# A change to a kernel

A Trainium2 kernel in raw Bass. Each change is traced through the code before it is run; then its result is given, and at the end why.

## The inputs

From the reference program:

~~~python
D_MODEL = 1024
BATCH = 1
SEQ = 256
DEPTH = 2
MEM_LEN = 256
CONV_DIM = 512
CONV_WIDTH = 3
MLA_HEADS = 8
QK_NOPE_DIM = 64
QK_ROPE_DIM = 32
V_HEAD_DIM = 64
Q_RANK = 384
KV_RANK = 256
ROPE_BASE = 10000.0
Q_BLOCK = 128
XATTN_HEADS = 4
XATTN_HEAD_DIM = D_MODEL // XATTN_HEADS
N_EXPERTS = 64
TOP_K = 8
N_GROUPS = 8
TOPK_GROUPS = 4
EXPERT_DIM = 256
SHARED_DIM = 256
ROUTE_SCALE = 2.5
LN_EPS = 1e-5
RMS_EPS = 1e-6
DEEPNORM_ALPHA = (2 * DEPTH) ** 0.25
DEEPNORM_BETA = (8 * DEPTH) ** -0.25
IN_SPLIT_SIZES = (CONV_DIM, CONV_DIM, CONV_DIM, Q_RANK, KV_RANK, QK_ROPE_DIM, D_MODEL, D_MODEL)
IN_DIM = 3 * CONV_DIM + Q_RANK + KV_RANK + QK_ROPE_DIM + 2 * D_MODEL
kernel_name = 'hybrid_conv_mla_memxattn_moe_deepnorm'
~~~

The reference program's inputs, by name, type and shape:

~~~text
x: float32 [1, 256, 1024]
mem: float32 [1, 256, 1024]
positions: int32 [1, 256]
w_in: float32 [2, 1024, 4256]
w_conv: float32 [2, 3, 1, 512]
w_conv_out: float32 [2, 512, 1024]
q_norm: float32 [2, 384]
w_uq: float32 [2, 384, 768]
kv_norm: float32 [2, 256]
w_uk: float32 [2, 256, 512]
w_uv: float32 [2, 256, 512]
w_attn_out: float32 [2, 512, 1024]
w_mix_out: float32 [2, 1024, 1024]
ln1_g: float32 [2, 1024]
ln1_b: float32 [2, 1024]
w_xq: float32 [2, 1024, 1024]
w_xk: float32 [2, 1024, 1024]
w_xv: float32 [2, 1024, 1024]
w_xo: float32 [2, 1024, 1024]
ln2_g: float32 [2, 1024]
ln2_b: float32 [2, 1024]
w_router: float32 [2, 1024, 64]
router_bias: float32 [2, 64]
w_gate: float32 [2, 64, 1024, 256]
w_up: float32 [2, 64, 1024, 256]
w_down: float32 [2, 64, 256, 1024]
ws_gate: float32 [2, 1024, 256]
ws_up: float32 [2, 1024, 256]
ws_down: float32 [2, 256, 1024]
ln3_g: float32 [2, 1024]
ln3_b: float32 [2, 1024]
~~~

## The kernel

This version passes the check below. Parts that the changes do not touch are left out, as marked.

~~~python
from contextlib import ExitStack
import numpy as np
import concourse.bass as bass
from concourse import mybir
ALU = mybir.AluOpType
ACT = mybir.ActivationFunctionType
AX_X = mybir.AxisListType.X
F32 = mybir.dt.float32
F32R = mybir.dt.float32r
I32 = mybir.dt.int32
P = 128
D_MODEL = 1024
SEQ = 256
DEPTH = 2
MEM_LEN = 256
# ... lines 16 to 22 left out
V_DIM = 64
# ... lines 24 to 27 left out
X_DIM = D_MODEL // X_HEADS
# ... lines 29 to 36 left out
ALPHA = (2 * DEPTH) ** 0.25
MLA_SCALE = QK ** -0.5
X_SCALE = X_DIM ** -0.5
TT = SEQ // P
KC = D_MODEL // P
BANK = 512
# ... lines 43 to 54 stand in the diff
FAR = 1e4
TAKEN = 3e30
# ... lines 57 to 67 left out
WORK = 4
# ... lines 69 to 73 left out
SETUP_USES = 1
# ... lines 75 to 79 left out
LOADS = ["xk0", "cq", "ckv_uv", "c", "h", "b", "uq_uk", "ga0", "ga1", "gb0", "gb1", "conv_out", "attn_out",
         "mix0", "mix1", "xk1", "xq0", "xq1", "xv0", "xv1", "xo0", "xo1", "shared", "down_router"]
DENSE_USES = len(LOADS) // RING
# ... lines 83 to 86 left out
PAR_LN = PAR_CONV + CONV_WIDTH * (CONV_DIM // P)
PAR_BIAS = PAR_LN + 6 * KC
N_PAR = PAR_BIAS + EXPERTS
SMALL_LOADS = 1 + 3 * DEPTH
N_ROWS = DEPTH * PAR_LN
NORM_LOADS = 7
def build_trunk(nc, x, mem, positions, w_in, w_conv, w_conv_out, q_norm, w_uq, kv_norm, w_uk, w_uv,
                w_attn_out, w_mix_out, ln1_g, ln1_b, w_xq, w_xk, w_xv, w_xo, ln2_g, ln2_b,
                w_router, router_bias, w_gate, w_up, w_down, ws_gate, ws_up, ws_down, ln3_g, ln3_b, out):
    with ExitStack() as ctx:
        def sb(name, shape, dt=F32):
            return ctx.enter_context(nc.sbuf_tensor(name, shape, dt))
        def sem(name):
            return ctx.enter_context(nc.semaphore(name))
        ring = sb("ring", [P, RING, SLOT])
        memT = sb("memT", [P, KC, MEM_LEN])
# ... lines 103 to 106 left out
        ident = sb("ident", [P, P])
# ... lines 108 to 136 left out
        with (nc.sbuf_tensor("X", [P, TT, D_MODEL], F32) as X, nc.sbuf_tensor("XT", [P, KC, SEQ], F32) as XT,
              nc.sbuf_tensor("arena", [P, 20 * 1024], F32) as arena):
# ... lines 139 to 147 left out
        K = 1024
# ... lines 149 to 157 left out
        gb = view(0, 2, D_MODEL)
        XN = view(16 * K, TT, D_MODEL)
# ... lines 160 to 187 left out
        sharedT = view(5 * K + 512, 2, SEQ)
        shared_act = view(2 * K + 512, 2, SEQ)
# ... lines 190 to 211 left out
        mem_sb = view(0, TT, D_MODEL)
        ang = view(2 * K, 8, TT * HALF_ROPE)
        par_rows = view(4 * K, P)
        work = [ctx.enter_context(nc.psum_tensor(f"work{b}", [P, BANK], F32)) for b in range(WORK)]
# ... lines 216 to 222 stand in the diff
        consts_ready = sem("consts_ready")
# ... lines 224 to 228 left out
        rows_filled = sem("rows_filled")
        shared_act_ready = sem("shared_act_ready")
        slot_loaded = [sem(f"slot_loaded{s}") for s in range(UNITS + 1)]
        filled = [sem(f"filled{b}") for b in range(WORK)]
        taken = [sem(f"taken{b}") for b in range(WORK)]
# ... lines 234 to 249 left out
        norm_ready = [sem("norm_ready_0"), sem("norm_ready_1")]
        ln_loaded = sem("ln_loaded")
        ln_applied = sem("ln_applied")
        first_applied = sem("first_applied")
        layer_done = sem("layer_done")
# ... lines 255 to 258 left out
        shared_down = sem("shared_down")
        sel_ready = sem("sel_ready")
        sel_gate_ready = sem("sel_gate_ready")
        gate_up_done = sem("gate_up_done")
# ... lines 263 to 271 left out
        gather_ready = [sem("gather_ready_a"), sem("gather_ready_b")]
        down_filled = [sem("down_filled_0"), sem("down_filled_1")]
# ... lines 274 to 277 left out
        out_stored = sem("out_stored")
        def alone(eng, s, value):
            eng.wait_ge(s, value)
            eng.sem_inc(passed, 1)
        def ordered(eng, s):
# ... lines 283 to 287 left out
            def tell(ins, semaphore, value):
                last[0] = (semaphore, value)
                return ins.then_inc(semaphore, 1)
            def take(ins, l, stage, i=0):
                b, k = job(stage, i)
                return tell(ins, taken[b], l * BANK_USES[b] + k)
# ... lines 294 to 302 left out
        def wait_filled(eng, l, stage, i=0):
            b, n = job(stage, i)
            eng.wait_ge(filled[b], l * BANK_USES[b] + n)
            return work[b]
        def wait_taken(eng, l, stage, count=None, first=0):
            last = {}
            for i in range(first, JOBS[stage] if count is None else first + count):
                b, n = job(stage, i)
# ... lines 311 to 329 stand in the diff
            return ring[:, slot, at:at + k * n].rearrange("p (k n) -> p k n", k=k)
# ... lines 331 to 336 left out
        block = ctx.enter_context(nc.Block())
# ... lines 338 to 344 stand in the diff
                          "gb0": (IN_GB, BANK), "gb1": (IN_GB + BANK, BANK)}
# ... lines 346 to 348 left out
            def sources(name, l, s):
                if name in by_feature or name[:-1] in square:
                    if name in by_feature:
                        at, n = by_feature[name]
                        w = layer_of(w_in, l)
                    else:
                        at, n = BANK * int(name[-1]), BANK
                        w = layer_of(square[name[:-1]], l)
                    v = w[:, at:at + n].rearrange("(p k) n -> p k n", k=KC)
                    dst = chunks(s, KC, n)
                    return [(dst[:, 0:4], v[:, 0:4]), (dst[:, 4:8], v[:, 4:8])]
                if name == "ckv_uv":
                    n = KV_RANK + ROPE
                    return [(chunks(s, KC, n), layer_of(w_in, l)[:, IN_KV:IN_KV + n].rearrange("(p k) n -> p k n", k=KC)),
                            (chunks(s, 2, 512, KC * n), layer_of(w_uv, l).rearrange("(k p) n -> p k n", p=P))]
                if name == "uq_uk":
                    n = HEADS * QK
                    return [(chunks(s, 3, n), layer_of(w_uq, l).rearrange("(k p) n -> p k n", p=P)),
                            (chunks(s, 2, 512, 3 * n), layer_of(w_uk, l).rearrange("(k p) n -> p k n", p=P))]
                if name in ("conv_out", "attn_out"):
                    w = layer_of(w_conv_out if name == "conv_out" else w_attn_out, l)
                    v = w.rearrange("(k p) n -> p k n", p=P)
                    dst = chunks(s, 4, D_MODEL)
                    return [(dst[:, 0:2], v[:, 0:2]), (dst[:, 2:4], v[:, 2:4])]
                if name in ("mix0", "mix1", "xo0", "xo1"):
                    at = BANK * int(name[-1])
                    w = layer_of(w_mix_out if name[:3] == "mix" else w_xo, l)
                    v = w[:, at:at + BANK].rearrange("(k p) n -> p k n", p=P)
                    dst = chunks(s, KC, BANK)
                    return [(dst[:, 0:4], v[:, 0:4]), (dst[:, 4:8], v[:, 4:8])]
                if name == "shared":
                    return [(chunks(s, KC, EXPERT_DIM), layer_of(ws_gate, l).rearrange("(p k) n -> p k n", k=KC)),
                            (chunks(s, KC, EXPERT_DIM, SLOT // 2), layer_of(ws_up, l).rearrange("(p k) n -> p k n", k=KC))]
                assert name == "down_router"
                return [(chunks(s, 2, D_MODEL), layer_of(ws_down, l).rearrange("(k p) n -> p k n", p=P)),
                        (chunks(s, KC, EXPERTS, 2 * D_MODEL), layer_of(w_router, l).rearrange("(p k) n -> p k n", k=KC))]
# ... lines 385 to 398 left out
            def load_ln(l, g, b, which):
                sp.wait_ge(ln_applied, l * 3 + which + 1)
                for j, w in ((0, g), (1, b)):
                    sp.dma_start(gb[:, j, :], w[bass.ds(l, 1)].rearrange("o d -> (o d)").partition_broadcast(P)
                                 ).then_inc(ln_loaded, 16)
# ... lines 404 to 422 stand in the diff
                for n, name in enumerate(LOADS):
                    s = n % RING
                    if n < RING:
                        wait_unit_read(UNITS * RING_USES + s, base * BODY_PAIRS, base * (2 * BODY_PAIRS))
                    else:
# ... lines 428 to 446 stand in the diff
                        else:
                            dst = dst.rearrange("p (k n) -> p k n", k=KC)
                            src = (e_gate, e_up)[i][bass.ds(pair_first + part, 1)].rearrange("o p k f -> (o p) k f")
                        sp.dma_start(dst, src).then_inc(slot_loaded[u], 16)
# ... lines 451 to 499 stand in the diff
            tell(pool.memset(bodies[:, :], 0), consts_ready, 1)
            step(pool.memset(ident[:, :], 0.0))
# ... lines 502 to 509 left out
            tell(pool.affine_select(out=ident[:, :], in_=ident[:, :], compare_op=ALU.not_equal, fill=1.0,
# ... lines 511 to 516 stand in the diff
            pool.dma_start(par_all[:, :, PAR_BIAS:], router_bias.partition_broadcast(P)).then_inc(norm_loaded, 16)
            restart()
            pool.sem_inc(ln_applied, 1)
            def inverse_root(dst, src, ready):
                pool.tensor_tensor(dst, src, minus_half[:, :], ALU.pow).then_inc(ready, 1)
            for l in range(DEPTH):
# ... lines 523 to 532 left out
                for c in (0, 2):
                    m = mask[:, c * P:(c + 1) * P]
                    ins = pool.affine_select(out=m, in_=m, compare_op=ALU.is_ge, fill=MASKED,
                                             base=0, pattern=[[-1, P]], channel_multiplier=1)
# ... lines 537 to 543 left out
                def apply_norm(which, t):
# ... lines 545 to 549 left out
                    ins = pool.tensor_tensor(X[:, t, :], X[:, t, :], gb[:, 1, :], ALU.add)
# ... lines 551 to 571 left out
        def _(pe):
# ... lines 573 to 591 left out
            def wait_load(uses, name):
                n = LOADS.index(name)
                pe.wait_ge(slot_loaded[n % RING], snap(pe, (uses + (n // RING + 1)) * 32))
                return n % RING
# ... lines 596 to 601 left out
            def wait_job(l, stage, i):
                bank, n = job(stage, i)
                if n > seen.get(bank, -1):
                    pe.wait_ge(taken[bank], l * BANK_USES[bank] + n)
                    seen[bank] = n
            def in_order(l, stage):
                def arrived(k):
# ... lines 609 to 611 left out
            def tile_arrives(l, stage, t):
                def arrived(k):
                    if k % (KC // 2) == 0:
                        wait_job(l, stage, 2 * t + k * 2 // KC)
# ... lines 616 to 634 stand in the diff
                for i in range(4):
# ... lines 636 to 641 left out
            def transpose_tile(l, stage, norms, t):
                for half in range(2):
                    pe.wait_ge(norm_ready[half], l * 6 + (2 * norms + t + 1))
# ... lines 645 to 656 left out
            def by_feature(l, stage, i, src, weights, at=0, arrived=None):
                w = open_job(l, stage, i)
                k = weights.shape[1]
                for m in range(2):
                    cols = slice(at + m * P, at + (m + 1) * P)
                    mm = accumulate(w[:, m * SEQ:(m + 1) * SEQ], [(weights[:, c, cols], src[:, c, :]) for c in range(k)],
                                    arrived)
                close_job(mm, stage, i)
                return mm
            more, start = pe.alloc_register("pe_rounds"), pe.alloc_register("pe_start")
            done = 0
            for l in range(DEPTH):
# ... lines 669 to 677 stand in the diff
                    by_token(l, "cq", t, t, XT, chunks(s, KC, Q_RANK), Q_RANK, arrived=in_order(l, "xT0"))
                s = wait_load(uses, "ckv_uv")
                for t in range(TT):
                    by_token(l, "ckv", t, t, XT, chunks(s, KC, KV_RANK + ROPE), KV_RANK + ROPE)
                for name in ("c", "h"):
                    s = wait_load(uses, name)
# ... lines 684 to 693 left out
                s = wait_load(uses, "b")
                for i in range(2):
                    by_feature(l, "b", i, XT, chunks(s, KC, BANK), i * 2 * P)
                s = wait_load(uses, "uq_uk")
# ... lines 698 to 812 left out
                for i in range(4):
                    s = wait_load(uses, f"xo{i % 2}")
                    by_token(l, "xo", i, i // 2, xoT, chunks(s, KC, BANK), BANK,
                             arrived=in_order(l, "xoT") if i == 0 else first_tile if i == 3 else None)
                s = wait_load(uses, "down_router")
                w_down_sb = chunks(s, 2, D_MODEL)
# ... lines 819 to 824 left out
                slot = wait_load(uses, "shared")
                def share(t, w, part):
                    weights = chunks(slot, KC, EXPERT_DIM, (part // 2) * SLOT // 2)
                    cols = slice((part % 2) * P, (part % 2 + 1) * P)
                    return accumulate(w[:, part * P:(part + 1) * P],
                                      [(weights[:, c, cols], XT[:, c, t * P:(t + 1) * P]) for c in range(KC)])
# ... lines 831 to 835 left out
                share(0, w, 2)
                close_job(route(1), "router")
                close_job(share(0, w, 3), "shared", 0)
                w = open_job(l, "shared", 1)
# ... lines 840 to 860 stand in the diff
                        src = sel[:, :, :, t, :].rearrange("p k e s -> p (k e) s")
                        for part in (x_hi, x_lo):
                            mm = pe.matmul(dst[:, :, t, :], part[:, t, c * P:(c + 1) * P], src,
                                           start=(part is x_hi), stop=(part is x_lo))
                    mm.then_inc(gather_filled[c % 2], 1)
# ... lines 866 to 870 left out
                for b in range(WORK):
                    last = SETUP_USES + max(n for n in range(n_jobs) if n % WORK == b) // WORK + 1
                    if last > seen.get(b, -1):
                        pe.wait_ge(taken[b], l * BANK_USES[b] + last)
                        seen[b] = last
                before = snap(pe, base * 2 + l)
                pe.wait_ge(ident_r_ready, 1)
# ... lines 878 to 890 stand in the diff
                pe.wait_ge(gated_ready, before + 1)
# ... lines 892 to 905 left out
                def scatter_straight(b, k, pairs):
                    for half in range(2):
                        pe.wait_ge(hi_ready[half], pairs)
                        pe.wait_ge(lo_ready[half], pairs)
                    scatter(b, k, ((0, 0), (1, 0), (2, 1), (3, 1))).then_inc(straight_done, 1)
# ... lines 911 to 929 stand in the diff
                                arrived.append(wait_unit(3 * q + 1))
                            if k == 0:
                                pe.wait_ge(gather_ready[c % 2], (batch + b) * (KC // 2) + (c // 2 + 1))
                            for e in range(2):
# ... lines 934 to 938 left out
                                rows = slice(e * TT * SLOTS, (e + 1) * TT * SLOTS)
                                mm = pe.matmul(work[0][rows, :],
                                               gathered_pair(b, c, k)[:, rows],
# ... lines 942 to 948 stand in the diff
                        if k == 0:
                            pe.wait_ge(sel_ready, batch + (b + 2))
                        pe.wait_ge(gather_ready[1], (batch + (b + 1)) * (KC // 2) + k)
                        gather(2 * k, 3)
                        pe.wait_ge(hid_ready, pairs + (q + 1))
# ... lines 954 to 960 stand in the diff
                        for half in range(2):
                            w = work[1 + half]
# ... lines 963 to 968 left out
                            mm.then_inc(down_filled[half], 1)
                        if k == 2:
                            pe.wait_ge(sel_gate_ready, batch + (b + 2))
# ... lines 972 to 984 stand in the diff
                    pe.reg_mov(start, 0)
                    alone(pe, routing_ready, l + 1)
# ... lines 987 to 990 left out
                for half in range(2):
                    pe.wait_ge(gather_ready[half], (done * 2 + (l + 1)) * (KC // 2))
        @block.scalar
        def _(act):
            step, tell, take, settle, restart = ordered(act, act_order)
            act.dma_start(pos_i[:, :], positions.rearrange("o (t p) -> p (o t)", p=P),
                           allow_slow_non_contiguous=True).then_inc(small_loaded, 16)
            for at, w in ((PAR_Q, q_norm), (PAR_KV, kv_norm), (PAR_CONV, w_conv.rearrange("l w o d -> l (w o d)"))):
                v = w.rearrange("l (c p) -> l c p", p=P)
# ... lines 1000 to 1005 stand in the diff
                           scale=0.5).then_inc(sines_ready, 1)
# ... lines 1007 to 1044 left out
            for l in range(DEPTH):
# ... lines 1046 to 1125 left out
                def round_input(t):
                    act.copy(by_chunk(x_hi, t), in_chunks(X, t)).then_inc(x_hi_ready, 1)
# ... lines 1128 to 1136 left out
                for t in range(TT):
                    if t == 1:
                        act.wait_ge(ln_applied, l * 3 + 3)
                        round_input(1)
                    w = wait_filled(act, l, "shared", t)
                    act.activation(shared_act[:, :, t * P:(t + 1) * P], w[:, 0:2 * P].rearrange("p (m t) -> p m t", m=2),
                                   ACT.Silu).then_inc(shared_act_ready, 1)
                def take_gather(b, c, bank, count):
                    act.wait_ge(gather_filled[0], count)
                    act.copy(gathered(b, c), work[bank][:, :].rearrange("p (k n) -> p k n", k=BATCH)
                             ).then_inc(gather_ready[0], 1)
                def take_gated(count):
                    act.wait_ge(gated_filled, count)
# ... lines 1150 to 1156 stand in the diff
                act.wait_ge(slot_gate_ready, before + 1)
                act.reg_mov(more, 1)
                with act.Fori(0, more) as r:
                    with act.Fori(0, BODIES) as i:
                        pairs = act.snap((base + r * BODIES + i) * BODY_PAIRS)
                        halves = act.snap((base + r * BODIES + i) * (2 * BODY_PAIRS))
                        batch = act.snap((base + r * BODIES + i) * 2 + l)
                        for q in range(BODY_PAIRS):
                            b, k = q // BATCH, q % BATCH
                            act.wait_ge(gate_up_done, halves + 2 * (BODY_PAIRS + q + 1))
# ... lines 1167 to 1169 left out
                            act.activation(hid, work[0][:, 0:EXPERT_DIM], ACT.Silu).then_inc(silu_ready, 1)
                            take_gather(1 - b, 2 * k, 3, (batch + (b + 1)) * (KC // 2) + (k + 1))
                            for half in range(2):
                                act.wait_ge(down_filled[half], pairs + (q + 1 + BODY_PAIRS * half))
# ... lines 1174 to 1183 left out
        def _(dve):
            step, tell, take, settle, restart = ordered(dve, dve_order)
# ... lines 1186 to 1192 stand in the diff
            dve.wait_ge(ident_ready, 1)
# ... lines 1194 to 1199 stand in the diff
            step(dve.tensor_copy(par_all[:, :, 0:PAR_LN], moe_sum[0][:, 0:N_ROWS].rearrange("p (l n) -> p l n", l=DEPTH)))
            then(dve.tensor_copy(pos_f, pos_i[:, :]))
# ... lines 1202 to 1210 left out
            for src, dst, c in ((0, 2, c1), (2, 4, c2), (4, 5, c3)):
                then(dve.scalar_tensor_tensor(out=ang[:, dst, :], in0=ang[:, 1, :], scalar=-c, in1=ang[:, src, :],
                                              op0=ALU.mult, op1=ALU.add))
            dve.tensor_scalar(ang[:, 3, :], ang[:, 5, :], 3.1415925, -3.1415925, ALU.min, ALU.max
                              ).then_inc(angles_ready, 1)
# ... lines 1216 to 1226 stand in the diff
                def shift(t):
# ... lines 1228 to 1231 left out
                for t in range(TT):
                    for half in range(2):
                        if between and t == 1 and half == 1:
                            between()
                        cols = slice(half * BANK, (half + 1) * BANK)
# ... lines 1237 to 1263 left out
                for half in range(2):
                    cols = slice(half * BANK, (half + 1) * BANK)
# ... lines 1266 to 1271 left out
                tell(dve.scalar_tensor_tensor(out=X[:, 0, :], in0=centred, scalar=ln_rstd[:, 0:1],
                                              in1=gb[:, 1, :], op0=ALU.mult, op1=ALU.add), layer_done, 1)
                for half in range(2):
                    cols = slice(half * BANK, (half + 1) * BANK)
# ... lines 1276 to 1282 stand in the diff
                    for c in range(2):
# ... lines 1284 to 1301 left out
            for l in range(DEPTH):
                base = done
# ... lines 1304 to 1452 left out
                then(dve.tensor_tensor(biased, score, bias, ALU.add))
                for t in range(TT):
# ... lines 1455 to 1461 stand in the diff
                    own = gs.unsqueeze(2).to_broadcast([P, GROUPS, GROUPS])
                    rows = slice(t * GROUPS, (t + 1) * GROUPS)
# ... lines 1464 to 1475 left out
                    step(dve.match_replace(marked[:, t, :], top8[:, t, :], masked[:, t, :], TAKEN))
# ... lines 1477 to 1490 stand in the diff
                then(dve.tensor_scalar(gate_sum[:, :], gate_sum[:, :], ROUTE_SCALE / ALPHA, None, ALU.mult))
                gates_t = gates[:, :, :].rearrange("p e t -> p t e")
                pos_t = pos[:, :, :].rearrange("p e t -> p t e")
# ... lines 1494 to 1500 stand in the diff
                                       w[:, 0:TT * EXPERTS].rearrange("p (t e) -> p t e", t=TT), ALU.add))
# ... lines 1502 to 1517 left out
                def take_gated(b, count):
                    dve.wait_ge(gated_ready, count)
                    dve.tensor_scalar(selT[:, b, :, :], gated, 0.0, None, ALU.is_gt).then_inc(selT_ready, 1)
                    dve.tensor_reduce(slot_gate[:, b, :], gated, AX_X, ALU.add).then_inc(slot_gate_ready, 1)
                def take_gather(b, c, bank, count):
                    dve.wait_ge(gather_filled[1], count)
                    dve.tensor_copy(gathered(b, c), work[bank][:, :].rearrange("p (k n) -> p k n", k=BATCH)
                                    ).then_inc(gather_ready[1], 1)
                settle()
                before = snap(dve, base * 2 + l)
# ... lines 1528 to 1534 stand in the diff
                for n in range(2, P // SLOTS):
                    then(dve.tensor_scalar(busiest[:, 2:3], busiest[:, 0:1], float(n * SLOTS), None, ALU.is_gt))
                    then(dve.tensor_tensor(busiest[:, 1:2], busiest[:, 1:2], busiest[:, 2:3], ALU.add))
# ... lines 1538 to 1544 left out
                with dve.Fori(0, more) as r:
                    with dve.Fori(0, BODIES) as i:
                        pairs = dve.snap((base + r * BODIES + i) * BODY_PAIRS)
                        batch = dve.snap((base + r * BODIES + i) * 2 + l)
                        for q in range(BODY_PAIRS):
# ... lines 1550 to 1555 left out
                            dve.wait_ge(silu_ready, pairs + (q + 1))
# ... lines 1557 to 1564 left out
                            for half in range(2):
                                cols = slice(half * BANK, (half + 1) * BANK)
# ... lines 1567 to 1599 left out
~~~

## The check

Each version is built for the chip and then run in the instruction-level simulator with its race detector on. The run must end, and the outputs must be finite and agree with the reference within bounds. A version can fail by a data race, a semaphore race, a deadlock, NaN or inf, wrong values, a read of memory that it has not written, or a refusal by the build. The simulator fills memory that was never written with NaN and refuses most reads of bytes that still belong to an earlier tile. The race detector takes semaphore waits and drains, with what follows from them, as order. Queue order serves between TensorE's matmuls and transposes, except in the row-tile case below; on another engine it does not order a compute instruction's write after an earlier compute instruction's read, whatever the distance. It also counts as data races, when nothing orders them, two engines on one PSUM bank and 32-partition quadrant, reads included; two matmuls from different row tiles of one tiling mode into one bank and quadrant; and two Pool instructions in which different Q7 cores both read or both write the same 16 partitions, the cores being counted from each operand's start partition. A wait on an engine's compute instruction covers its earlier compute instructions. Most reads of SBUF or PSUM bytes last written under another tensor's name are refused, padding included.

## Change 1, to the kernel above

~~~diff
--- before.py
+++ after.py
@@ -43,12 +43,14 @@
 SLOT = KC * BANK
 RING = 6
 UNITS = 8
-EXTRA = UNITS
+LONG = UNITS + 1
+LONG_BODIES = 3
 SLOTS = 32
 PAIRS = EXPERTS // 2
 BATCH = 4
 BODY_PAIRS = 2 * BATCH
 BODIES = PAIRS // BODY_PAIRS
+FIRST_BANKS = (3, 1, 2)
 RING_USES = 3 * BODY_PAIRS // UNITS
 PADDED = EXPERTS + 2 * BATCH
 MASKED = -1e30
@@ -216,7 +218,8 @@
         moe_sum = [ctx.enter_context(nc.psum_tensor(f"moe_sum{b}", [P, BANK], F32)) for b in range(4)]
         passed = sem("passed")
         x_loaded = sem("x_loaded")
-        mem_loaded = sem("mem_loaded")
+        mem_loaded = [sem("mem_loaded_0"), sem("mem_loaded_1")]
+        first_half_loaded = sem("first_half_loaded")
         small_loaded = sem("small_loaded")
         norm_loaded = sem("norm_loaded")
         ident_ready = sem("ident_ready")
@@ -311,19 +314,18 @@
                 last[b] = n
             for b, n in last.items():
                 eng.wait_ge(taken[b], l * BANK_USES[b] + n)
-        def in_halves(q, first=False):
-            return q == BODY_PAIRS - 1 or (first and q < 3)
-        def place_of(m, first=False):
-            if not first:
+        def in_halves(q, j):
+            return q < 3 if j == 0 else q >= BATCH if j is None else False
+        def place_of(m, j):
+            if j is None:
                 return m % UNITS, m // UNITS + 1
-            return (m, 1) if m <= UNITS else ((m - UNITS - 1) % UNITS, (m - UNITS - 1) // UNITS + 2)
-        def units_used(u, l, body, first=False):
-            n = body * RING_USES
-            if u < RING:
-                return n + (l + 1) * DENSE_USES
-            if u == UNITS - 1:
-                return n + DEPTH - (l if first else l + 1)
-            return l if u == EXTRA else n
+            n = j * 3 * BODY_PAIRS + m
+            return n % LONG, n // LONG + 1
+        def units_used(u, l, base, body, j):
+            if u == UNITS:
+                return l * (LONG_BODIES * 3 * BODY_PAIRS // LONG)
+            n = body * RING_USES - (l + 1) if j is None else base * RING_USES - l
+            return n + (l + 1) * DENSE_USES if u < RING else n + DEPTH
         def snap(eng, value):
             return value if isinstance(value, int) else eng.snap(value)
         def chunks(slot, k, n, at=0):
@@ -338,7 +340,9 @@
         @block.sync
         def _(sp):
             m2 = mem.rearrange("o s d -> (o s) d")
-            sp.dma_start(mem_sb, m2.rearrange("(t p) d -> p t d", p=P)).then_inc(mem_loaded, 16)
+            sp.sem_inc(slot_loaded[0], 16)
+            for t in range(TT):
+                sp.dma_start(mem_sb[:, t, :], m2[t * P:(t + 1) * P, :]).then_inc(mem_loaded[t], 16)
             x2 = x.rearrange("o s d -> (o s) d")
             by_feature = {"cq": (IN_Q, Q_RANK), "c": (IN_C, BANK), "h": (IN_H, BANK), "b": (IN_B, BANK),
                           "ga0": (IN_GA, BANK), "ga1": (IN_GA + BANK, BANK),
@@ -404,19 +408,16 @@
             e_gate = w_gate.rearrange("l e (p k) f -> (l e) p k f", k=KC)
             e_up = w_up.rearrange("l e (p k) f -> (l e) p k f", k=KC)
             e_down = w_down.rearrange("l e (p k) d -> (l e) p k d", k=2)
-            def wait_unit_read(m, pairs, halves, first=False, second=False):
-                if first:
-                    prev = m - UNITS - 1 if m <= 2 * UNITS else m - UNITS
-                elif second and m < UNITS:
-                    prev = m - (UNITS - 1) if m < UNITS - 1 else m - 2 * UNITS + 1
-                else:
-                    prev = m - UNITS
-                q, part = divmod(prev, 3)
+            def wait_unit_read(m, pairs, halves, j=None):
+                q, part = divmod(m - (UNITS if j is None else LONG), 3)
                 if part == 2:
                     alone(sp, down_filled[1], snap(sp, pairs + (q + 1)))
                 else:
-                    late = part if in_halves(q % BODY_PAIRS, first or (second and q < 0)) else 1
-                    alone(sp, gate_up_done, snap(sp, halves + (2 * q + late + 1)))
+                    if q >= 0:
+                        split = in_halves(q, j)
+                    else:
+                        split = j is not None and in_halves(q + BODY_PAIRS, j - 1)
+                    alone(sp, gate_up_done, snap(sp, halves + (2 * q + (part if split else 1) + 1)))
             more, start = sp.alloc_register("sp_rounds"), sp.alloc_register("sp_start")
             base = 0
             for l in range(DEPTH):
@@ -428,19 +429,22 @@
                         wait_read(l, n - RING)
                     if name == "xq1":
                         load_ln(l, ln1_g, ln1_b, 0)
-                    for dst, src in sources(name, l, s):
-                        sp.dma_start(dst, src).then_inc(slot_loaded[s], 16)
+                    for i, (dst, src) in enumerate(sources(name, l, s)):
+                        if l == 0 and n == 0 and i == 0:
+                            sp.dma_start(dst, src).then_inc(first_half_loaded, 16)
+                        else:
+                            sp.dma_start(dst, src).then_inc(slot_loaded[s], 16)
                     if l == 0 and n == 0:
                         sp.dma_start(X[:, :, :], x2.rearrange("(t p) d -> p t d", p=P)).then_inc(x_loaded, 16)
                 load_ln(l, ln2_g, ln2_b, 1)
-                def load_unit(m, pair_first, first=False, experts=range(2)):
-                    u, (q, part) = place_of(m, first)[0], divmod(m, 3)
+                def load_unit(m, pair_first, j=None, experts=range(2)):
+                    u, (q, part) = place_of(m, j)[0], divmod(m, 3)
                     for i in experts:
                         dst = unit[u][:, i * SLOT // 2:(i + 1) * SLOT // 2]
                         if part == 2:
                             dst = dst.rearrange("p (k n) -> p k n", k=2)
                             src = e_down[bass.ds(pair_first + i, 1)].rearrange("o p k d -> (o p) k d")
-                        elif in_halves(q, first):
+                        elif in_halves(q, j):
                             dst = dst.rearrange("p (e n) -> p e n", e=2)
                             src = (e_gate, e_up)[i][bass.ds(pair_first, 2), :, part * (KC // 2):(part + 1) * (KC // 2), :
                                                     ].rearrange("e p k f -> p e (k f)")
@@ -451,49 +455,50 @@
                 first = [l * EXPERTS + 2 * q for q in range(BODY_PAIRS)]
                 for m in (0, 1):
                     wait_read(l, len(LOADS) - RING + m)
-                    load_unit(m, first[0], True)
+                    load_unit(m, first[0], 0)
                 b, n = job("xscores", X_HEADS - 1)
                 alone(sp, filled[b], l * BANK_USES[b] + n)
-                load_unit(EXTRA, first[EXTRA // 3], True, (0,))
+                load_unit(UNITS, first[UNITS // 3], 0, (0,))
                 b, n = job("xpT", JOBS["xpT"] - 1)
                 alone(sp, filled[b], l * BANK_USES[b] + n)
-                load_unit(6, first[2], True)
+                load_unit(6, first[2], 0)
                 for m in (2, 3):
                     wait_read(l, len(LOADS) - RING + m)
-                    load_unit(m, first[m // 3], True)
-                load_unit(7, first[2], True)
+                    load_unit(m, first[m // 3], 0)
+                load_unit(7, first[2], 0)
                 alone(sp, ln_applied, l * 3 + 3)
-                load_unit(EXTRA, first[EXTRA // 3], True, (1,))
+                load_unit(UNITS, first[UNITS // 3], 0, (1,))
                 for m in (4, 5):
                     wait_read(l, len(LOADS) - RING + m)
-                    load_unit(m, first[m // 3], True)
-                def load_body(body, pair_firsts, units, first=False, second=False):
+                    load_unit(m, first[m // 3], 0)
+                def load_body(body, pair_firsts, units, j=None):
                     pairs, halves = snap(sp, (body + 1) * BODY_PAIRS), snap(sp, (body + 1) * (2 * BODY_PAIRS))
                     for m in units:
-                        wait_unit_read(m, pairs, halves, first, second)
-                        load_unit(m, pair_firsts[m // 3], first)
+                        wait_unit_read(m, pairs, halves, j)
+                        load_unit(m, pair_firsts[m // 3], j)
                 def firsts(i):
                     return [l * EXPERTS + i * (2 * BODY_PAIRS) + 2 * q for q in range(BODY_PAIRS)]
-                load_body(base, first, range(EXTRA + 1, UNITS * RING_USES), True)
-                load_body(base + 1, firsts(1), range(UNITS * RING_USES), second=True)
-                load_body(base + 2, firsts(2), range(UNITS * RING_USES))
+                for j in range(LONG_BODIES):
+                    load_body(base + j, firsts(j), range(0 if j else LONG, UNITS * RING_USES), j)
                 sp.reg_mov(more, 1)
-                sp.reg_mov(start, 3)
+                sp.reg_mov(start, LONG_BODIES)
                 with sp.Fori(0, more) as r:
                     with sp.Fori(start, BODIES) as i:
                         load_body(sp.snap(base + r * BODIES + i), [sp.snap(n) for n in firsts(i)], range(UNITS * RING_USES))
                     sp.reg_mov(start, 0)
                     alone(sp, routing_ready, l + 1)
                     sp.reg_load(more, rounds[0:1, bass.ds(l, 1)])
-                alone(sp, down_filled[1], snap(sp, (base + 1) * BODY_PAIRS + (EXTRA // 3 + 1)))
+                alone(sp, down_filled[1], snap(sp, (base + LONG_BODIES + 1) * BODY_PAIRS))
                 load_ln(l, ln3_g, ln3_b, 2)
                 base = sp.value_load(bodies[0:1, l + 1:l + 2], min_val=BODIES * (l + 1), max_val=4 * BODIES * DEPTH)
             out_tiles = out.rearrange("o (t p) d -> p (o t) d", p=P)
             sp.wait_ge(layer_done, 1)
             sp.dma_start(out_tiles[:, 0, :], X[:, 0, :]).then_inc(out_stored, 16)
-            sp.wait_ge(ln_applied, 3 * DEPTH + 1)
-            sp.dma_start(out_tiles[:, 1, :], X[:, 1, :]).then_inc(out_stored, 16)
-            sp.wait_ge(out_stored, 32)
+            for half in range(2):
+                cols = slice(half * BANK, (half + 1) * BANK)
+                sp.wait_ge(layer_done, half + 2)
+                sp.dma_start(out_tiles[:, 1, cols], X[:, 1, cols]).then_inc(out_stored, 16)
+            sp.wait_ge(out_stored, 48)
         @block.gpsimd
         def _(pool):
             step, tell, take, settle, restart = ordered(pool, pool_order)
@@ -511,6 +516,7 @@
                                     base=0, pattern=[[-1, P]], channel_multiplier=1), ident_ready, 1)
             tell(pool.affine_select(out=earlier[:, :], in_=earlier[:, :], compare_op=ALU.is_ge, fill=1.0,
                                     base=0, pattern=[[-1, P]], channel_multiplier=1), consts_ready, 2)
+            pool.wait_ge(x_loaded, 16)
             for j, w in enumerate((ln1_g, ln1_b, ln2_g, ln2_b, ln3_g, ln3_b)):
                 pool.dma_start(par_all[:, :, PAR_LN + j * KC:PAR_LN + (j + 1) * KC],
                                w.rearrange("l (p k) -> p l k", k=KC)).then_inc(norm_loaded, 16)
@@ -616,19 +622,17 @@
                 return arrived
             pe.sem_inc(gate_up_done, 2 * BODY_PAIRS)
             pe.sem_inc(down_filled[1], BODY_PAIRS)
-            pe.sem_inc(slot_loaded[UNITS - 1], 32 * DEPTH)
+            for u in range(RING, UNITS):
+                pe.sem_inc(slot_loaded[u], 32 * DEPTH)
             pe.wait_ge(ident_ready, 1)
-            pe.wait_ge(mem_loaded, 16)
-            for b in range(WORK):
-                for c in range(2):
-                    for t in range(TT):
+            for t in range(TT):
+                pe.wait_ge(mem_loaded[t], 16)
+                for b in range(WORK):
+                    for c in range(2):
                         mm = pe.transpose(work[b][:, (c * TT + t) * P:(c * TT + t + 1) * P],
                                           mem_sb[:, t, 2 * b + c::KC], ident[:, :])
-                mm.then_inc(filled[b], 1)
-            for b in range(WORK):
-                pe.wait_ge(taken[b], SETUP_USES)
-            pe.wait_ge(small_loaded, SMALL_LOADS * 16)
-            pe.transpose(moe_sum[0][:, 0:N_ROWS], par_rows[0:N_ROWS, :], ident[0:N_ROWS, 0:N_ROWS]).then_inc(rows_filled, 1)
+                    if t == TT - 1:
+                        mm.then_inc(filled[b], 1)
             def transpose_norm(l, stage, norms):
                 for half in range(2):
                     pe.wait_ge(norm_ready[half], l * 6 + 2 * norms + 2)
@@ -669,9 +673,23 @@
                 base = done
                 seen.clear()
                 uses = snap(pe, base * RING_USES + l * DENSE_USES)
-                s = wait_load(uses, "xk0")
+                def first_weights(k):
+                    if k % 2 == 0:
+                        pe.wait_ge(taken[k // 2], SETUP_USES)
+                    if k == KC // 2:
+                        wait_load(uses, "xk0")
+                if l == 0:
+                    s = LOADS.index("xk0")
+                    pe.wait_ge(first_half_loaded, 16)
+                else:
+                    s = wait_load(uses, "xk0")
                 for i in range(2):
-                    by_feature(l, "xk0", i, memT, chunks(s, KC, BANK), i * 2 * P)
+                    by_feature(l, "xk0", i, memT, chunks(s, KC, BANK), i * 2 * P,
+                               arrived=first_weights if l == 0 and i == 0 else None)
+                    if l == 0 and i == 0:
+                        pe.wait_ge(small_loaded, SMALL_LOADS * 16)
+                        pe.transpose(moe_sum[0][:, 0:N_ROWS], par_rows[0:N_ROWS, :], ident[0:N_ROWS, 0:N_ROWS]
+                                     ).then_inc(rows_filled, 1)
                 transpose_norm(l, "xT0", 0)
                 s = wait_load(uses, "cq")
                 for t in range(TT):
@@ -840,21 +858,24 @@
                 for part in range(4):
                     mm = share(1, w, part)
                 close_job(mm, "shared", 1)
+                def add_shared(t, half, c):
+                    if half == 0 and c == 0:
+                        wait_job(l, "shared", t)
+                    return pe.matmul(moe_sum[2 * t + half][:, :], sharedT[:, c, t * P:(t + 1) * P],
+                                     w_down_sb[:, c, half * BANK:(half + 1) * BANK],
+                                     start=(c == 0), stop=False, skip_group_check=True)
+                for c in range(2):
+                    add_shared(0, 0, c)
                 pe.wait_ge(chosen_ready, l + 1)
                 w = open_job(l, "place")
                 both = chosen.rearrange("p t e -> p (t e)")
                 pe.matmul(w[:, 0:2 * EXPERTS], earlier[:, :], both, start=True, stop=True)
                 mm = pe.matmul(w[:, 2 * EXPERTS:4 * EXPERTS], ones, both, start=True, stop=True)
                 close_job(mm, "place")
-                def add_shared(t, half, c):
-                    if half == 0 and c == 0:
-                        wait_job(l, "shared", t)
-                    return pe.matmul(moe_sum[2 * t + half][:, :], sharedT[:, c, t * P:(t + 1) * P],
-                                     w_down_sb[:, c, half * BANK:(half + 1) * BANK],
-                                     start=(c == 0), stop=False, skip_group_check=True)
-                shared_products = [(t, half, c) for t in range(TT) for half in range(2) for c in range(2)]
-                for t, half, c in shared_products[0:4]:
-                    add_shared(t, half, c)
+                for t, half in ((0, 1), (1, 0), (1, 1)):
+                    for c in range(2):
+                        mm = add_shared(t, half, c)
+                mm.then_inc(shared_down, 1)
                 def gather(c, bank):
                     dst = work[bank][:, :].rearrange("p (k t s) -> p k t s", t=TT, s=SLOTS)
                     for t in range(TT):
@@ -878,13 +899,9 @@
                 pe.wait_ge(x_split_ready, l * TT + TT)
                 pe.wait_ge(sel_ready, before + 1)
                 for c in range(KC):
-                    if c >= 2:
-                        pe.wait_ge(gather_ready[c % 2], before * (KC // 2) + c // 2)
-                    gather(c, (3, 1)[c % 2])
-                    if c % 2 == 0:
-                        mm = add_shared(*shared_products[4 + c // 2])
-                        if c == KC - 2:
-                            mm.then_inc(shared_down, 1)
+                    if c >= 3:
+                        pe.wait_ge(gather_ready[(c - 3) % 2], before * (KC // 2) + ((c - 3) // 2 + 1))
+                    gather(c, FIRST_BANKS[c % 3])
                     if c == 1:
                         pe.wait_ge(sel_gate_ready, before + 1)
                         transpose_gated()
@@ -911,19 +928,19 @@
                 def scatter_crossed(b, k, pairs):
                     pe.wait_ge(straight_done, pairs)
                     scatter(b, k, ((2, 0), (3, 0), (0, 1), (1, 1))).then_inc(scattered, 1)
-                def expert_body(body, first=False):
-                    loaded = [snap(pe, units_used(u, l, body, first) * 32) for u in (0, RING, UNITS - 1, EXTRA)]
+                def expert_body(body, j=None):
+                    loaded = [snap(pe, units_used(u, l, base, body, j) * 32) for u in (0, RING, UNITS)]
                     pairs = snap(pe, body * BODY_PAIRS)
                     batch = snap(pe, body * 2 + l)
                     for q in range(BODY_PAIRS):
                         b, k = q // BATCH, q % BATCH
                         def wait_unit(m):
-                            u, n = place_of(m, first)
-                            pe.wait_ge(slot_loaded[u], loaded[max(0, u - RING + 1)] + 32 * n)
+                            u, n = place_of(m, j)
+                            pe.wait_ge(slot_loaded[u], loaded[(u >= RING) + (u >= UNITS)] + 32 * n)
                             return unit[u]
                         if k == 3:
                             pe.wait_ge(gated_ready, batch + (b + 2))
-                        halves = in_halves(q, first)
+                        halves = in_halves(q, j)
                         arrived = [wait_unit(3 * q + i) for i in range(1 if halves else 2)]
                         for c in range(KC):
                             if halves and c == KC // 2:
@@ -942,7 +959,7 @@
                                                w, start=(c == 0), stop=(c == KC - 1))
                             if c % (KC // 2) == KC // 2 - 1:
                                 mm.then_inc(gate_up_done, 1)
-                        if not (first and q == 0):
+                        if not (j == 0 and q == 0):
                             if k == 1:
                                 pe.wait_ge(selT_ready, batch + (b + 1))
                             scatter_straight((b - (k == 0)) % 2, (k - 1) % BATCH, pairs + q)
@@ -954,7 +971,7 @@
                         for c in range(2):
                             mm = pe.transpose(work[0][:, c * P:(c + 1) * P], hid[:, c::2], ident[:, :])
                         mm.then_inc(hidT_filled, 1)
-                        if not (first and q == 0):
+                        if not (j == 0 and q == 0):
                             scatter_crossed((b - (k == 0)) % 2, (k - 1) % BATCH, pairs + q)
                         pe.wait_ge(hidT_ready, pairs + (q + 1))
                         wd_unit = wait_unit(3 * q + 2)
@@ -972,13 +989,12 @@
                             transpose_gated()
                         pe.wait_ge(gather_ready[0], (batch + (b + 1)) * (KC // 2) + (k + 1))
                         gather(2 * k + 1, 3)
-                        if first and q >= BODY_PAIRS - 4:
+                        if j == 0 and q >= BODY_PAIRS - 4:
                             add_input(q - (BODY_PAIRS - 4))
-                expert_body(base, first=True)
-                expert_body(snap(pe, base + 1))
-                expert_body(snap(pe, base + 2))
+                for j in range(LONG_BODIES):
+                    expert_body(snap(pe, base + j), j)
                 pe.reg_mov(more, 1)
-                pe.reg_mov(start, 3)
+                pe.reg_mov(start, LONG_BODIES)
                 with pe.Fori(0, more) as r:
                     with pe.Fori(start, BODIES) as i:
                         expert_body(pe.snap(base + r * BODIES + i))
@@ -1000,6 +1016,10 @@
                 for n in range(DEPTH):
                     first = n * PAR_LN + at
                     act.dma_start(par_rows[first:first + v.shape[1], :], v[n]).then_inc(small_loaded, 16)
+            for b in (1, 3):
+                act.wait_ge(filled[b], 1)
+                act.copy(memT[:, 2 * b:2 * b + 2, :], work[b][:, :].rearrange("p (c t) -> p c t", c=2)
+                         ).then_inc(taken[b], 1)
             act.wait_ge(angles_ready, 1)
             act.activation(sin[:, :, :], ang[:, 3, :].rearrange("p (t f) -> p t f", t=TT), ACT.Sin)
             act.activation(cos[:, :, :], ang[:, 3, :].rearrange("p (t f) -> p t f", t=TT), ACT.Sin,
@@ -1150,7 +1170,7 @@
                     act.copy(gated, work[0][:, :].rearrange("p (k t) -> p k t", k=BATCH)).then_inc(gated_ready, 1)
                 before = snap(act, base * 2 + l)
                 for c in range(0, KC, 2):
-                    take_gather(0, c, 3, before * (KC // 2) + (c // 2 + 1))
+                    take_gather(0, c, FIRST_BANKS[c % 3], before * (KC // 2) + (c // 2 + 1))
                     if c == 0:
                         take_gated(before + 1)
                 act.wait_ge(selT_ready, before + 1)
@@ -1186,7 +1206,7 @@
             def then(ins):
                 step(ins)
                 settle()
-            for b in range(WORK):
+            for b in (0, 2):
                 dve.wait_ge(filled[b], 1)
                 dve.tensor_copy(memT[:, 2 * b:2 * b + 2, :], work[b][:, :].rearrange("p (c t) -> p c t", c=2)
                                 ).then_inc(taken[b], 1)
@@ -1194,6 +1214,11 @@
             dve.tensor_copy(ident_r[:, :], ident[:, :]).then_inc(ident_r_ready, 1)
             step(dve.memset(par[:, PAR_LN + 4 * KC:PAR_LN + 5 * KC], 1.0))
             step(dve.memset(par[:, PAR_LN + 5 * KC:PAR_LN + 6 * KC], 0.0))
+            dve.wait_ge(x_loaded, 16)
+            for t in range(TT):
+                for half in range(2):
+                    cols = slice(half * BANK, (half + 1) * BANK)
+                    dve.tensor_copy(XN[:, t, cols], X[:, t, cols]).then_inc(norm_ready[half], 1)
             dve.wait_ge(small_loaded, SMALL_LOADS * 16)
             dve.wait_ge(consts_ready, 2)
             dve.wait_ge(rows_filled, 1)
@@ -1216,11 +1241,6 @@
             dve.wait_ge(sines_ready, 1)
             then(dve.tensor_tensor(cos[:, :, :], cos[:, :, :], cos[:, :, :], ALU.mult))
             then(dve.tensor_scalar(cos[:, :, :], cos[:, :, :], -2.0, 1.0, ALU.mult, ALU.add))
-            dve.wait_ge(x_loaded, 16)
-            for t in range(TT):
-                for half in range(2):
-                    cols = slice(half * BANK, (half + 1) * BANK)
-                    dve.tensor_copy(XN[:, t, cols], X[:, t, cols]).then_inc(norm_ready[half], 1)
             restart()
             def add_and_normalize(l, stage, which, between=None):
                 dve.wait_ge(ln_applied, l * 3 + which + 1)
@@ -1276,7 +1296,9 @@
                     dve.wait_ge(norm_ready[half], l * 6 + 7)
                     step(dve.tensor_tensor(X[:, 1, cols], XN[:, 1, cols], gb[:, 0, cols], ALU.mult))
                 settle()
-                tell(dve.tensor_tensor(X[:, 1, :], X[:, 1, :], gb[:, 1, :], ALU.add), ln_applied, l * 3 + 4)
+                for half in range(2):
+                    cols = slice(half * BANK, (half + 1) * BANK)
+                    tell(dve.tensor_tensor(X[:, 1, cols], X[:, 1, cols], gb[:, 1, cols], ALU.add), layer_done, half + 2)
             def norm_transposed(l, stage, which):
                 for i in (1, 3):
                     w = wait_filled(dve, l, stage, i)
@@ -1455,7 +1477,15 @@
                     for g in range(GROUPS):
                         step(dve.max(top2[:, t * GROUPS + g, :], biased[:, t, g * 8:(g + 1) * 8]))
                 settle()
+                def share(t):
+                    dve.wait_ge(shared_act_ready, l * TT + (t + 1))
+                    w = wait_filled(dve, l, "shared", t)
+                    cols = slice(t * P, (t + 1) * P)
+                    take(dve.scalar_tensor_tensor(out=sharedT[:, :, cols], in0=shared_act[:, :, cols], scalar=1.0 / ALPHA,
+                                                  in1=w[:, 2 * P:4 * P].rearrange("p (m t) -> p m t", m=2),
+                                                  op0=ALU.mult, op1=ALU.mult), l, "shared", t)
                 then(dve.tensor_tensor(group_score, top2[:, :, 0], top2[:, :, 1], ALU.add))
+                share(0)
                 for t in range(TT):
                     gs = group_score[:, t * GROUPS:(t + 1) * GROUPS]
                     other = gs.unsqueeze(1).to_broadcast([P, GROUPS, GROUPS])
@@ -1477,14 +1507,7 @@
                 settle()
                 tell(dve.tensor_scalar(chosen, marked, TAKEN, None, ALU.is_equal), chosen_ready, l + 1)
                 settle()
-                def share(t):
-                    dve.wait_ge(shared_act_ready, l * TT + (t + 1))
-                    w = wait_filled(dve, l, "shared", t)
-                    cols = slice(t * P, (t + 1) * P)
-                    take(dve.scalar_tensor_tensor(out=sharedT[:, :, cols], in0=shared_act[:, :, cols], scalar=1.0 / ALPHA,
-                                                  in1=w[:, 2 * P:4 * P].rearrange("p (m t) -> p m t", m=2),
-                                                  op0=ALU.mult, op1=ALU.mult), l, "shared", t)
-                share(0)
+                share(1)
                 then(dve.tensor_tensor(weight, score, chosen, ALU.mult))
                 then(dve.tensor_reduce(gate_sum[:, :], weight, AX_X, ALU.add))
                 then(dve.reciprocal(gate_sum[:, :], gate_sum[:, :]))
@@ -1494,7 +1517,6 @@
                 then(dve.tensor_tensor(gates_t[:, :, 0:EXPERTS], weight,
                                        gate_sum[:, :].unsqueeze(2).to_broadcast([P, TT, EXPERTS]), ALU.mult))
                 step(dve.tensor_copy(gates[:, EXPERTS:PADDED, :], gates[:, 0:2 * BATCH, :]))
-                share(1)
                 w = wait_filled(dve, l, "place")
                 then(dve.tensor_scalar(pos_t[:, :, 0:EXPERTS], chosen, -FAR, FAR, ALU.mult, ALU.add))
                 step(dve.tensor_tensor(pos_t[:, :, 0:EXPERTS], pos_t[:, :, 0:EXPERTS],
@@ -1528,7 +1550,7 @@
                 build_sel(slice(0, 2 * BATCH))
                 build_gated(slice(0, 2 * BATCH), before + 1)
                 for c in range(1, KC, 2):
-                    take_gather(0, c, 1, before * (KC // 2) + (c // 2 + 1))
+                    take_gather(0, c, FIRST_BANKS[c % 3], before * (KC // 2) + (c // 2 + 1))
                     if c == 1:
                         take_gated(0, before + 1)
                 then(dve.tensor_scalar(busiest[:, 1:2], busiest[:, 0:1], float(SLOTS), 1.0, ALU.is_gt, ALU.add))
~~~

### Trace

1. Hunks in order.
- Constants: `EXTRA` goes; `LONG` = 9, `LONG_BODIES` = 3, `FIRST_BANKS` = (3, 1, 2).
- Semaphores: two `mem_loaded`, new `first_half_loaded`.
- `in_halves`, `place_of`, `units_used`: nine-slot ring for three bodies, then eight slots.
- SP: mem in two DMAs, `sem_inc(slot_loaded[0], 16)`, first xk0 half on its own semaphore, new `wait_unit_read`, later `down_filled[1]` wait, final store in halves.
- Pool: a wait on `x_loaded`.
- PE: presets for units 6 and 7, mem transposes by t, `first_weights`, the row transpose moved, `add_shared` regrouped, three-bank first gather, `expert_body(…, j)`.
- ACT: copies of banks 1 and 3 to memT; gather banks.
- DVE: banks 0 and 2; XN copies earlier; final add in halves; `share(0)`, `share(1)` earlier; gather banks.

2. Do the slot counts agree? `DENSE_USES` = 24/6 = 4 and `RING_USES` = 3. Three long bodies hold 72 units, so 72/9 = 8 uses per slot. At layer 0, slot 0 enters with `base*3 - 0 + 4` = 4 uses, matching the dense loads. Body 3 gives `3*3 - 1 + 4` = 12 = 4 + 8. Slots 6 and 7 start at DEPTH = 2 uses, and PE presets 64 on both. In layer 1, with base 4, slot 6 has 12 - 1 + 2 = 13 = 2 + 8 + 3. Slot 8 has `l*8`. The index `(u >= RING) + (u >= UNITS)` picks 0, 1 or 2 correctly. Counts close.

3. Is a slot overwritten before it is read? Within long bodies n = 24j + m and the previous tenant is n - 9. For j = 1, m = 0: n = 24, slot 6; the previous n = 15 is also slot 6, pair 5 part 0. The code takes `divmod(-9, 3)` = (-3, 0), and `in_halves(5, 0)` is False, so it waits for both halves of pair 5. For j = 0, m = 9 the previous unit is m = 0, pair 0, split, wait 2*0 + 0 + 1 over the body's offset of 16. That is the first-half increment, which follows every read of the k < 4 unit.

4. Body 3 uses m - 8 although its predecessor used nine slots; does that miss the true tenant? Slot u was last used by n = 63 + u, body unit 15 + u; the wait names unit 16 + u. For u = 2 the tenant is unit 17 (pair 5 down) and the wait is on pair 6 gate/up, later on PE. For u = 5 the tenant is unit 20 and the wait is on pair 7. For u = 7 the tenant is unit 22 and the wait is on pair 7 down. The Trainium skill's TensorE page says matmuls complete in program order, so each wait is late enough. With q < 0 and j None, `split` is False, which is merely conservative. The next layer's dense loads follow an ordinary body, always, since start = 3 and BODIES = 4.

5. Slot 8 now lives to the end of body 2. Before `load_ln(ln3)` SP waits `(base + 4) * 8` on `down_filled[1]`; with the preset of 8, that is the last pair of body base + 2. The buffers behind unit 8 are among left-out lines; nothing printed writes them in that window.

6. Can `slot_loaded[0]` reach 32 early? It gets 16 from SP and 16 from the second-half DMA, and nothing else until load n = 6, which waits for a read. So 32 means the second half landed. The first half is awaited on `first_half_loaded` before chunk 0. `first_weights(k)` waits `taken[k//2]` at k = 0, 2, 4, 6 and the full load at k = 4. memT chunks 2b, 2b + 1 come from bank b, so each is written before its first read.

7. Is bank data complete when filled? t is the outer loop; `filled[b]` rises only at t = 1 after the last c, once per bank. These are plain transposes, so clearing bits for another column leaves data intact. ACT reads banks 1 and 3, DVE 0 and 2, each after `filled[b]`.

8. The `par_rows` transpose now follows xk0 job 0. Could a taker of that job overwrite `par_rows` in the arena? DVE waits `rows_filled` before its angle work, and ACT waits `angles_ready`, which DVE raises after that. Both are therefore ordered behind the transpose. No cycle: DVE and ACT take the setup banks before those waits.

9. XN copies move before `rows_filled`. XN starts at 16K; the printed setup views are at 0, 2K and 4K. `x_loaded` precedes the copies, and each half receives two increments, matching PE's wait for 2. Pool's new wait on `x_loaded` depends only on SP, whose first waits PE's presets satisfy.

10. Could moving `share` deadlock? DVE `share(0)` needs ACT's Silu and `filled` for shared 0; PE issues that straight after router 1, before any wait on `chosen_ready`. PE then does `add_shared(0, 0, c)` after `wait_job` shows sharedT tile 0 taken. DVE raises `chosen_ready`, then `share(1)` needs shared 1, already issued on PE ahead of place. PE issues place before waiting for `share(1)`; DVE waits for place afterwards. No circle. All eight products are issued, each bank starting at c = 0; `shared_down` goes on the last.

11. First gathers: banks 3, 1, 2, 3, 1, 2, 3, 1. At c = 3 PE waits `gather_ready[0]` at +1 (take of c = 0); at c = 7, `gather_ready[0]` at +3 (c = 4, bank 1). Takers use the same table: ACT 3, 2, 1, 3 and DVE 1, 3, 2, 1. Bank 2 is free because the loop over WORK waits every `taken`. Pair 0 waits `gather_ready` for all c before its down products use banks 1 and 2. The gated transpose still sits at c = 1 and both takers reach it after their first copy.

12. Final store: `layer_done` goes to 1, 2, 3, all by DVE. SP waits 2 for columns 0:512 and 3 for the rest. The multiplies are settled before the adds, and `out_stored` 48 counts three DMAs.

13. ACT and DVE reading PSUM, and the SBUF DMAs, are legal operands. The riskiest access is the reload of slots at the nine-to-eight change, closed by PE completion order against the wait on unit 16 + u. A remaining doubt is hidden aliasing of unit 8 or of sharedT written earlier. No fault follows from the printed lines, so a pass is forecast.

Verdict before the run: it passes the check (chance of passing: 83 in 100).

### Result

The version deadlocked.

~~~text
DeadlockException: Deadlock detected!
simulate(): machine quiescent with 22 timeline(s) still parked — deadlock:
  core 0 I-10093: parked on SemWait { wait: SyncWait { sync_type: semaphore, id: 128, ant_name: Some("filled3"), wait_mode: sem_ge_imm, wait_value: Some(29), wait_reg: None }, receive_overhead_ns: 7 }
  core 0 I-1669: parked on SemWait { wait: SyncWait { sync_type: semaphore, id: 138, ant_name: Some("squares_ready"), wait_mode: sem_ge_imm, wait_value: Some(5), wait_reg: None }, receive_overhead_ns: 8 }
  core 0 I-5097: parked on SemWait { wait: SyncWait { sync_type: semaphore, id: 116, ant_name: Some("slot_loaded0"), wait_mode: sem_ge_reg, wait_value: None, wait_reg: Some("PE_tmp_5094") }, receive_overhead_ns: 12 }
  core 0 I-771: parked on SemWait { wait: SyncWait { sync_type: semaphore, id: 126, ant_name: Some("filled1"), wait_mode: sem_ge_imm, wait_value: Some(30), wait_reg: None }, receive_overhead_ns: 0 }
[cut]
~~~

## Trying a fix

The message shows PE, by the register name PE_tmp_5094, parked on slot_loaded0 with a register count. Layer 0 waits in the dense part and long bodies use plain numbers, so this is likely layer 1's wait_load(uses, "xk0"). By then slot 0 has 4 dense uses, 72/9 = 8 from the long bodies and 3 from body 3: 15, and xk0 makes 16, or 512. But uses is still base * RING_USES + l * DENSE_USES = 12 + 4, so the wait is for 17 * 32 = 544. The next load of slot 0, uq_uk, first needs xk0 read. The parked waits on filled1, filled3 and squares_ready likely follow. The change subtracted the lost use per layer in units_used, not in uses. PE's dense count must drop by l; every wait_load reads it, whereas a further preset would falsify the expert counts.

~~~diff
--- before.py
+++ after.py
@@ -673,5 +673,5 @@
                 base = done
                 seen.clear()
-                uses = snap(pe, base * RING_USES + l * DENSE_USES)
+                uses = snap(pe, base * RING_USES + l * (DENSE_USES - 1))
                 def first_weights(k):
                     if k % 2 == 0:
~~~

Layer 1's first wait on slot 0 becomes 16 * 32 = 512, exactly what xk0's two DMAs reach, and slots 1 to 5 agree by the same sum. Extra rounds add 3 uses per body to both sides. Its four dense uses end at 19, which equals units_used for layer 1 with base 4: 12 - 1 + 8. Layer 0 keeps zero. The risk left is a race or an aliasing fault in layer 1 that the deadlock hid, chiefly around the last slot. Chance of passing: 86 in 100.

The patched version passed the check.

The pass confirms the count: with `DENSE_USES - 1` the run ends, no race is reported, and the values agree over both layers. The patch cures the fault: it lowers a wait to the loads that really happen, adds no order and gives up no part of the change. The likely followers named in the cause rest on left-out lines, though none stayed parked. The patched version was not run on a chip.

## Why change 1 failed

The rule comes from the code: a load wait must name uses that really happen, and PE's two formulas for the same slot must agree at each change of layer. Before the change, the first body still gave slots 0 to 5 three uses each, so `base * RING_USES + l * DENSE_USES` was exact. A chip would hang too (not run): the wait is unsatisfiable, which the Trainium skill's page on debugging hangs names as a cause of hangs.

The trace in hindsight. Step 2 went wrong. It recounted only `units_used` and ended "Counts close." It never put layer 1 into `uses`, a line that the change leaves alone. Step 6 tested slot 0's total for layer 0 only, where that line is right because l = 0. Step 13's "No fault follows from the printed lines" is false for the same reason: the diff prints the `uses` line as context.

Step 2 had all it needed: "4 + 8" uses after the long bodies, and three more for the last body. The new `- l` in `units_used` was the printed sign that every ring slot loses one use per layer. The patched version carries that same loss into `uses`.

Steps 3 and 4 hold on recount; their waits count bodies and pairs, not slot uses. The trace named no second fault, and the run of the patched version showed none.

To carry over. When a change alters how many loads each ring slot gets per layer, recount every wait on that slot's semaphore for the second layer, including the waits whose lines the diff does not touch.
